# A change to a kernel

A Trainium2 kernel in Tile for eight cores. Each change is traced through the code before it is run; then its result is given, and at the end why.

## The reference

~~~python
import jax, jax.numpy as jnp
from jax import lax
import numpy as np
D_MODEL = 2048
BATCH = 1
SEQ = 256
DEPTH = 2
MLSTM_WIDTH = D_MODEL
MLSTM_HEADS = 4
MLSTM_HEAD_DIM = MLSTM_WIDTH // MLSTM_HEADS
CHUNK = 128
QK_CONV = 5
FGATE_BIAS_LO = 3.0
FGATE_BIAS_HI = 6.0
CONV_WIDTH = D_MODEL
CONV_KERNEL = 31
EPS = 1e-6
_SIZES = (MLSTM_WIDTH,) * 5 + (4 * MLSTM_HEADS,) + (CONV_WIDTH,) * 3 + (D_MODEL,) * 2
N_IN = int(sum(_SIZES))
_OFFSETS = tuple(int(o) for o in np.cumsum(_SIZES)[:-1])
GATE_OFFSET = 5 * MLSTM_WIDTH
kernel_name = "bidir_mlstm_conformer_conv_gated_hybrid"
def rms_norm(x, w):
    xf = x.astype(jnp.float32)
    y = xf * lax.rsqrt(jnp.mean(xf * xf, axis=-1, keepdims=True) + EPS)
    return (y * w.astype(jnp.float32)).astype(x.dtype)
def layer_norm(x, w, b):
    xf = x.astype(jnp.float32)
    mu = jnp.mean(xf, axis=-1, keepdims=True)
    var = jnp.mean(jnp.square(xf - mu), axis=-1, keepdims=True)
    y = (xf - mu) * lax.rsqrt(var + EPS)
    return (y * w.astype(jnp.float32) + b.astype(jnp.float32)).astype(x.dtype)
def depthwise_conv(x, w):
    K = w.shape[0]
    return lax.conv_general_dilated(
        x, w[:, None, :].astype(x.dtype), window_strides=(1,),
        padding=[(K // 2, K // 2)],
        dimension_numbers=("NWC", "WIO", "NWC"),
        feature_group_count=x.shape[-1])
def mlstm_chunkwise(q, k, v, log_i, log_f):
    N, H, S, dh = q.shape
    nc = S // CHUNK
    def to_chunks(t):
        t = t.reshape((N, H, nc, CHUNK) + t.shape[3:])
        return jnp.moveaxis(t, 2, 0)
    xs = tuple(to_chunks(t) for t in (q, k, v, log_i, log_f))
    causal_in_chunk = jnp.tril(jnp.ones((CHUNK, CHUNK), dtype=bool))
    def step(carry, inp):
        C, n, m = carry
        qj, kj, vj, ij, fj = inp
        g = jnp.cumsum(fj, axis=-1)
        a = g + m[..., None]
        D = g[..., :, None] - g[..., None, :] + ij[..., None, :]
        D = jnp.where(causal_in_chunk, D, -jnp.inf)
        m_row = jnp.maximum(a, jnp.max(D, axis=-1))
        w_intra = jnp.exp(D - m_row[..., None])
        w_inter = jnp.exp(a - m_row)
        s = jnp.einsum("nhld,nhsd->nhls", qj, kj) * w_intra
        num = (jnp.einsum("nhls,nhse->nhle", s, vj)
               + w_inter[..., None] * jnp.einsum("nhld,nhde->nhle", qj, C))
        den = jnp.sum(s, axis=-1) + w_inter * jnp.einsum("nhld,nhd->nhl", qj, n)
        h = num / jnp.maximum(jnp.abs(den), jnp.exp(-m_row))[..., None]
        G = g[..., -1]
        b = G[..., None] - g + ij
        m_new = jnp.maximum(G + m, jnp.max(b, axis=-1))
        wk = jnp.exp(b - m_new[..., None])[..., None] * kj
        decay = jnp.exp(G + m - m_new)
        C_new = decay[..., None, None] * C + jnp.einsum("nhsd,nhse->nhde", wk, vj)
        n_new = decay[..., None] * n + jnp.sum(wk, axis=2)
        return (C_new, n_new, m_new), h
    init = (jnp.zeros((N, H, dh, dh), jnp.float32),
            jnp.zeros((N, H, dh), jnp.float32),
            jnp.zeros((N, H), jnp.float32))
    _, hs = lax.scan(step, init, xs)
    return jnp.moveaxis(hs, 0, 2).reshape(N, H, S, dh)
def hybrid_layer(x, norm_w, w_in, b_in, qk_conv_w, mlstm_norm_w, w_a,
                 dw_w, dw_b, ln_w, ln_b, w_b, w_out):
    B, S, _ = x.shape
    H, dh = MLSTM_HEADS, MLSTM_HEAD_DIM
    f32 = jnp.float32
    hn = rms_norm(x, norm_w)
    u = jnp.einsum("bsd,dn->bsn", hn, w_in) + b_in
    q, k, v, o, z_a, gates, glu_a, glu_b, z_b, g_a, g_b = jnp.split(u, _OFFSETS, axis=-1)
    qk = jax.nn.silu(depthwise_conv(jnp.concatenate([q, k], axis=-1), qk_conv_w))
    q, k = jnp.split(qk, 2, axis=-1)
    def heads(t):
        return t.reshape(B, S, H, dh).transpose(0, 2, 1, 3).astype(f32)
    qh, kh, vh = heads(q), heads(k) * (dh ** -0.5), heads(v)
    gates = gates.astype(f32).reshape(B, S, 4, H).transpose(2, 0, 3, 1)
    i_fw, f_fw, i_bw, f_bw = gates[0], gates[1], gates[2], gates[3]
    flip = lambda t: jnp.flip(t, axis=2)
    both = lambda fw, bw: jnp.concatenate([fw, flip(bw)], axis=0)
    h2 = mlstm_chunkwise(both(qh, qh), both(kh, kh), both(vh, vh),
                         both(i_fw, i_bw), jax.nn.log_sigmoid(both(f_fw, f_bw)))
    ht = h2[:B] + flip(h2[B:])
    ht = jax.nn.sigmoid(heads(o)) * ht
    ht = ht * lax.rsqrt(jnp.mean(ht * ht, axis=-1, keepdims=True) + EPS)
    ya = ht.transpose(0, 2, 1, 3).reshape(B, S, MLSTM_WIDTH) * mlstm_norm_w.astype(f32)
    ya = ya.astype(x.dtype) * jax.nn.silu(z_a)
    y_a = jnp.einsum("bsw,wd->bsd", ya, w_a)
    c = glu_a * jax.nn.sigmoid(glu_b)
    c = depthwise_conv(c, dw_w) + dw_b
    c = jax.nn.silu(layer_norm(c, ln_w, ln_b)) * jax.nn.silu(z_b)
    y_b = jnp.einsum("bsw,wd->bsd", c, w_b)
    merged = jax.nn.sigmoid(g_a) * y_a + jax.nn.sigmoid(g_b) * y_b
    return x + jnp.einsum("bsd,de->bse", merged, w_out)
def setup_float32(seed: int = 0) -> dict:
    key = jax.random.key(0)
    ks = jax.random.split(key, 16)
    f32 = jnp.float32
    L, D, H = DEPTH, D_MODEL, MLSTM_HEADS
    nrm = lambda k, shape, scale: scale * jax.random.normal(k, shape, f32)
    x = nrm(ks[0], (BATCH, SEQ, D), 1.0)
    norm_w = 1.0 + nrm(ks[1], (L, D), 0.02)
    w_in = nrm(ks[2], (L, D, N_IN), D ** -0.5)
    b_in = nrm(ks[3], (L, N_IN), 0.02)
    f_bias = jnp.linspace(FGATE_BIAS_LO, FGATE_BIAS_HI, H, dtype=f32)
    b_in = b_in.at[:, GATE_OFFSET + H:GATE_OFFSET + 2 * H].add(f_bias)
    b_in = b_in.at[:, GATE_OFFSET + 3 * H:GATE_OFFSET + 4 * H].add(f_bias)
    qk_conv_w = nrm(ks[4], (L, QK_CONV, 2 * MLSTM_WIDTH), QK_CONV ** -0.5)
    mlstm_norm_w = 1.0 + nrm(ks[5], (L, MLSTM_WIDTH), 0.02)
    w_a = nrm(ks[6], (L, MLSTM_WIDTH, D), MLSTM_WIDTH ** -0.5)
    dw_w = nrm(ks[7], (L, CONV_KERNEL, CONV_WIDTH), CONV_KERNEL ** -0.5)
    dw_b = nrm(ks[8], (L, CONV_WIDTH), 0.02)
    ln_w = 1.0 + nrm(ks[9], (L, CONV_WIDTH), 0.02)
    ln_b = nrm(ks[10], (L, CONV_WIDTH), 0.02)
    w_b = nrm(ks[11], (L, CONV_WIDTH, D), CONV_WIDTH ** -0.5)
    w_out = nrm(ks[12], (L, D, D), D ** -0.5)
    final_norm_w = 1.0 + nrm(ks[13], (D,), 0.02)
    return {"x": x, "norm_w": norm_w, "w_in": w_in, "b_in": b_in,
            "qk_conv_w": qk_conv_w, "mlstm_norm_w": mlstm_norm_w, "w_a": w_a,
            "dw_w": dw_w, "dw_b": dw_b, "ln_w": ln_w, "ln_b": ln_b, "w_b": w_b,
            "w_out": w_out, "final_norm_w": final_norm_w}
def reference_float32(x, norm_w, w_in, b_in, qk_conv_w, mlstm_norm_w, w_a, dw_w, dw_b,
              ln_w, ln_b, w_b, w_out, final_norm_w):
    for l in range(DEPTH):
        x = hybrid_layer(x, norm_w[l], w_in[l], b_in[l], qk_conv_w[l], mlstm_norm_w[l],
                         w_a[l], dw_w[l], dw_b[l], ln_w[l], ln_b[l], w_b[l], w_out[l])
    return rms_norm(x, final_norm_w)
_drawn_inputs = setup_float32
def setup_float32(seed=0):
    import zlib
    import numpy as np
    out = dict(_drawn_inputs(seed))
    spreads = {}
    factors = {'norm_w': 3.038,
     'mlstm_norm_w': 6.278,
     'dw_b': 5.337,
     'ln_w': 8.0,
     'ln_b': 8.0,
     'final_norm_w': 2.778}
    for name, (base, spread) in spreads.items():
        noise = np.random.default_rng([zlib.crc32(name.encode()), seed]).standard_normal(out[name].shape)
        drawn = base * np.exp(spread * noise) if base else spread * noise
        out[name] = __import__('jax').numpy.asarray(drawn.astype(out[name].dtype))
    for name, factor in factors.items():
        out[name] = (out[name] * factor).astype(out[name].dtype)
    return out
def setup_inputs():
    return {k: jnp.asarray(v).astype(jnp.bfloat16) for k, v in setup_float32(0).items()}
def reference(**inputs):
    out = reference_float32(**{k: v.astype(jnp.float32) for k, v in inputs.items()})
    return jax.tree.map(lambda v: v.astype(jnp.bfloat16), out)
~~~

## The kernel

This version passes the check below. Parts that the changes do not touch are left out, as marked.

~~~python
import concourse.bass as bass
from concourse import mybir
from concourse.libnrt import (
    PhysicalAddress,
    get_dma_mask_from_physical,
    logical_to_physical_core_id,
)
BF = mybir.dt.bfloat16
F32 = mybir.dt.float32
AF = mybir.ActivationFunctionType
OP = mybir.AluOpType
AX = mybir.AxisListType
POOL = mybir.EngineType.Pool
L, S, D, KT = 2, 256, 2048, 16
HD = 512
EPS = 1e-6
GATE = 5 * D
NW = 6
# ... lines 19 to 21 left out
R_NW, R_B, R_QK, R_MW, R_DW, R_DB, R_LW, R_LB, R_FW = 0, 2, 22, 42, 44, 106, 108, 110, 112
NROW = 114
Q, K, V, O, ZA, GA_, GB_, ZB, MGA, MGB = range(10)
# ... lines 25 to 32 left out
def kernel(tc, ins, outs):
    nc = tc.nc
    out = outs[0][0]
    act, vec, pe, pool = nc.scalar, nc.vector, nc.tensor, nc.gpsimd
    from contextlib import ExitStack
    with ExitStack() as st:
        cp = st.enter_context(tc.sbuf_pool(name="c", bufs=1))
        wp = st.enter_context(tc.sbuf_pool(name="w", bufs=1))
        gp = st.enter_context(tc.sbuf_pool(name="g", bufs=1))
# ... lines 42 to 52 stand in the diff
        act.activation(warm[:], warm[:], AF.Tanh)
        onesb = cp.tile([128, 128], BF, name="onesb")
        vec.memset(onesb[:], 1.0)
# ... lines 56 to 64 stand in the diff
        prow = [cp.tile([NROW, 128], BF, name=f"prow{l}") for l in range(L)]
        vbr = [cp.tile([1, 272], BF, name=f"vbr{l}") for l in range(L)]
        def load_params(l, eng, pid, eng2, pid2):
            r = prow[l]
            off = pid * 256
            b = ins["b_in"][l]
            eng.dma_start(out=r[R_B:R_B + 10, :],
                          in_=b[0:5 * D].rearrange("(s n) -> s n", n=D)[:, bass.ds(off, 256)].rearrange("s (h c) -> s h c", c=128))
            eng.dma_start(out=r[R_B + 10:R_B + 20, :],
                          in_=b[5 * D + 16:].rearrange("(s n) -> s n", n=D)[:, bass.ds(off, 256)].rearrange("s (h c) -> s h c", c=128))
            eng.dma_start(out=r[R_QK:R_QK + 20, :],
                          in_=ins["qk_conv_w"][l].rearrange("t (s n) -> (t s) n", n=D)[:, bass.ds(off, 256)].rearrange("s (h c) -> s h c", c=128))
            eng.dma_start(out=vbr[l][:, 0:256], in_=b[bass.ds(off + V * D, 256)].rearrange("(o c) -> o c", o=1))
            eng.dma_start(out=vbr[l][:, 256:272], in_=b[GATE:GATE + 16].rearrange("(o c) -> o c", o=1))
            eng2.dma_start(out=r[R_DW:R_DW + 62, :], in_=ins["dw_w"][l].rearrange("k (h c) -> (k h) c", c=128))
            eng2.dma_start(out=r[R_DB:R_DB + 2, :], in_=ins["dw_b"][l].rearrange("(h c) -> h c", c=128))
            eng2.dma_start(out=r[R_NW:R_NW + 2, :], in_=ins["norm_w"][l][bass.ds(pid2 * 256, 256)].rearrange("(h c) -> h c", c=128))
            eng2.dma_start(out=r[R_MW:R_MW + 2, :], in_=ins["mlstm_norm_w"][l].rearrange("(h c) -> h c", c=128))
# ... lines 83 to 116 stand in the diff
        onesf = cp.tile([128, 128], F32, name="onesf")
        onesr = cp.tile([128, 128], FR, name="onesr")
        mask = cp.tile([128, 2, 2, 256], BF, name="mask")
        mhalf = cp.tile([128, 2], F32, name="mhalf")
# ... lines 121 to 123 left out
        vec.tensor_copy(identf[:], ident[:])
        def late_constants():
            vec.memset(mask[:], 0.0)
            pool.affine_select(out=up[:], in_=onesf[:], pattern=[[1, 128]], compare_op=OP.is_ge, fill=0.0, base=0, channel_multiplier=-1)
            pool.affine_select(out=lo[:], in_=onesf[:], pattern=[[-1, 128]], compare_op=OP.is_ge, fill=0.0, base=0, channel_multiplier=1)
            for t in range(2):
                pool.affine_select(out=mask[:, 0, t, :], in_=mask[:, 0, t, :], pattern=[[-1, 256]], compare_op=OP.is_ge, fill=-1e30, base=128 * t, channel_multiplier=1)
# ... lines 131 to 143 stand in the diff
            pe.transpose(pt[:], prow[l][:], ident[0:NROW, 0:NROW])
            p = cp.tile([128, NROW], F32, name=f"par{l}")
            ph = cp.tile([128, NROW], F32, name=f"parh{l}")
            pq = cp.tile([128, NROW], F32, name=f"parq{l}")
            vec.tensor_copy(p[:], pt[:])
            vec.tensor_scalar(ph[:], p[:], 0.5, None, op0=OP.mult)
            vec.tensor_scalar(pq[:], p[:], 0.25, None, op0=OP.mult)
            pv = psm.tile([128, 272], F32, name="small")
            pe.matmul(pv[:], lhsT=onesb[0:1, :], rhs=vbr[l][:], start=True, stop=True)
            vb = cp.tile([128, 272], F32, name=f"vbb{l}")
            vec.tensor_copy(vb[:], pv[:])
            par.append(p)
            parh.append(ph)
# ... lines 157 to 166 stand in the diff
            dt_ = F32 if exact else FR
            dg = sp.tile([128, n, 128], dt_, name="dg" + name)
            vec.tensor_tensor(dg[:], identf[:].unsqueeze(1).broadcast_to([128, n, 128]),
                              cols.unsqueeze(2).broadcast_to([128, n, 128]), op=OP.mult)
# ... lines 171 to 193 stand in the diff
        def rstd_bcast(rr):
# ... lines 195 to 201 stand in the diff
            pool.tensor_tensor(rr[:], rr[:], mhalf[:, 0:2], op=OP.pow)
            return rr
        def init_rest():
            make_params(0)
            for j in range(2):
                tp = psm.tile([128, 256], BF, name="small")
# ... lines 208 to 216 left out
        with tc.collective(replica_groups=GROUPS, shared_outs=shared, sems=26) as cc:
            sem_i = [0]
            def bc(dst, src, pat="R p f -> S p R f"):
                s = cc.sems[sem_i[0]]
                sem_i[0] += 1
                inc = cc.remote_dma_broadcast_einops(dst, src, remote_sem=s, repeat=pat)
                cc.wait_inc(s, inc, acquire=[dst])
            def pair(dst, src):
# ... lines 225 to 227 left out
                for arm in tc.SwitchCoreId([POOL], n=128):
                    peer = logical_to_physical_core_id(arm.logical ^ 1, arm.node_id_4)
                    pa = PhysicalAddress.from_phys(peer)
                    mask_ = get_dma_mask_from_physical(arm.pa.phys, peer)
                    assert n is None or n == mask_.bit_count()
                    n = mask_.bit_count()
                    cc.remote_dma(dst, src, remote_sem=s, pid=pa.pnc, routing_id=pa.rid, dma_engine_mask=mask_)
# ... lines 235 to 245 stand in the diff
                                      start=(first and i == 0), stop=(last and i == len(ks) - 1))
                    return m
                def proj(s):
                    ps = pacc.tile([128, 2, 256], F32, name="acc")
                    for j in range(2):
                        m = mm(ps[:, j, :], W[l][s], j, korder, xk, True, True)
                    load_w()
                    return ps
                accs = [pacc.tile([128, 256], F32, name="acc") for _ in range(4)]
# ... lines 255 to 262 stand in the diff
                    init_rest()
                else:
# ... lines 265 to 277 stand in the diff
                        act.activation(dst[:, j, :], u[:, j, :], func, bias=col(pb, R_B + 2 * s, j), scale=scale)
                cb = sp.tile([128, 2, 256], BF, name="cb")
                for j in range(2):
                    ub = sp.tile([128, 256], F32, name="ub", bufs=2)
                    ua = sp.tile([128, 256], F32, name="ua", bufs=2)
                    vec.tensor_tensor(ub[:], accs[2 * j][:], rb[:], op=OP.mult)
                    vec.tensor_tensor(ua[:], accs[2 * j + 1][:], rb[:], op=OP.mult)
# ... lines 285 to 290 stand in the diff
                    pv = pacc.tile([128, 272], F32, name="acc")
# ... lines 292 to 304 stand in the diff
                    for j in range(2):
                        i = si * 2 + j
                        a = sp.tile([128, 256], F32, name="qacc", bufs=2)
                        for tap in range(5):
                            wcol = col(P, R_QK + tap * 4 + si * 2, j)
                            sl = qkpad[i][:, tap:tap + 256]
                            if tap == 0:
                                vec.tensor_scalar(a[:], sl, wcol, None, op0=OP.mult)
                            else:
                                vec.scalar_tensor_tensor(a[:], sl, wcol, a[:], op0=OP.mult, op1=OP.add)
# ... lines 315 to 324 stand in the diff
                ab = sp.tile([128, 2, 2], F32, name="ab")
                vec.scalar_tensor_tensor(ab[:], ff, -1.0, ff, op0=OP.mult, op1=OP.max)
                act.activation(ab[:], ab[:], AF.Exp, scale=-1.0)
                act.activation(ab[:], ab[:], AF.Ln, bias=1.0)
                vec.scalar_tensor_tensor(lg[:], ff, 0.0, ab[:], op0=OP.min, op1=OP.subtract)
                pg = psm.tile([128, 4], F32, name="small")
# ... lines 331 to 353 left out
                for i in range(4):
                    act.activation(wt[:, i, :], am[:, i, :], AF.Exp, bias=mx[:, i:i + 1])
                sco = sp.tile([128, 2, 256], BF, name="sco")
                for t in range(2):
                    ps = psm.tile([128, 256], F32, name="small")
                    for j in range(2):
# ... lines 360 to 368 stand in the diff
                for d in range(2):
                    for t in range(2):
                        i = 2 * d + t
                        vec.scalar_tensor_tensor(wt[:, i, :], ssum[:, t, :], 1.0, wt[:, i, :], op0=OP.mult, op1=OP.mult, accum_out=den[:, i:i + 1])
# ... lines 373 to 379 left out
                ptp = psm.tile([128, 2, 256], BF, name="small")
# ... lines 381 to 385 left out
                ph_ = psm.tile([128, 2, 256], F32, name="small")
# ... lines 387 to 389 left out
                ht = sp.tile([128, 2, 256], F32, name="ht")
                vec.scalar_tensor_tensor(ht[:], to[:], 1.0, ph_[:], op0=OP.add, op1=OP.mult)
                hsq = sp.tile([128, 2, 256], BF, name="hsq")
                act.activation(hsq[:], ht[:], AF.Square)
                pst = psm.tile([128, 2], F32, name="small")
                for t in range(2):
                    for j in range(2):
                        pe.matmul(pst[:, t:t + 1], lhsT=hsq[:, j, t * 128:(t + 1) * 128], rhs=onesb[:, 0:1], start=(j == 0), stop=(j == 1))
# ... lines 398 to 443 stand in the diff
                vec.tensor_scalar(lst[:], lst[:], 1.0 / D, None, op0=OP.mult)
                mu, m2 = lst[:, 0:2], lst[:, 2:4]
                ls2 = sp.tile([128, 4], F32, name="ls2")
                vec.tensor_tensor(ls2[:, 0:2], mu, mu, op=OP.mult)
                vec.tensor_tensor(ls2[:, 0:2], m2, ls2[:, 0:2], op=OP.subtract)
                vec.tensor_scalar(ls2[:, 0:2], ls2[:, 0:2], 0.0, EPS, op0=OP.max, op1=OP.add)
# ... lines 450 to 460 stand in the diff
                    act.activation(tcv[:, j, :], cn[:, j, :], AF.Tanh, bias=col(PH, R_LB, j), scale=col(PH, R_LW, j))
# ... lines 462 to 531 stand in the diff
~~~

## The check

Each version is built for the chip and then run in the instruction-level simulator with its race detector on. The run must end, and the outputs must be finite and agree with the reference within bounds. A version can fail by a data race, a semaphore race, a deadlock, NaN or inf, wrong values, a read of memory that it has not written, or a refusal by the build. The simulator fills memory that was never written with NaN and refuses most reads of bytes that still belong to an earlier tile. Tile gives a tile its slot at its first write; tiles of one tag take their slots in the order in which the code first writes them, while other ready work may be reordered; a deadlock over slots is found when the kernel is built.

## Change 1, to the kernel above

~~~diff
--- before.py
+++ after.py
@@ -42,11 +42,6 @@
         sp = st.enter_context(tc.sbuf_pool(name="s", bufs=1))
         pacc = st.enter_context(tc.psum_pool(name="pacc", bufs=5))
         psm = st.enter_context(tc.psum_pool(name="psm", bufs=3))
-        pid_s = nc.sync.partition_id()
-        pid_g = nc.gpsimd.partition_id()
-        pid_a = nc.scalar.partition_id()
-        pid_v = nc.vector.partition_id()
-        head_v = nc.vector.snap(pid_v // 2)
         FR = mybir.dt.float32r
         warm = cp.tile([128, 1], F32, name="warm")
         vec.memset(warm[:], 0.0)
@@ -56,9 +51,11 @@
         ident = cp.tile([128, 128], BF, name="ident")
         pool.affine_select(out=ident[:], in_=onesb[:], pattern=[[-1, 128]], compare_op=OP.is_equal, fill=0.0, base=0, channel_multiplier=1)
         x = ins["x"][0]
-        xt = [sp.tile([128, D], BF, name=f"xt{t}") for t in range(2)]
-        for t in range(2):
-            nc.sync.dma_start(out=xt[t][:], in_=x[t * 128:(t + 1) * 128, :])
+        xt = [[sp.tile([128, D // 2], BF, name=f"xt{h}{t}") for t in range(2)] for h in range(2)]
+        def load_x(h):
+            for t, eng in ((0, nc.sync), (1, nc.scalar)):
+                eng.dma_start(out=xt[h][t][:], in_=x[t * 128:(t + 1) * 128, h * (D // 2):(h + 1) * (D // 2)])
+        load_x(0)
         nw0r = cp.tile([16, 128], BF, name="nw0r")
         nc.scalar.dma_start(out=nw0r[:], in_=ins["norm_w"][0].rearrange("(r c) -> r c", c=128))
         xo = cp.tile([128, 2, 256], BF, name="xo")
@@ -83,34 +80,49 @@
             eng2.dma_start(out=r[R_LW:R_LW + 2, :], in_=ins["ln_w"][l].rearrange("(h c) -> h c", c=128))
             eng2.dma_start(out=r[R_LB:R_LB + 2, :], in_=ins["ln_b"][l].rearrange("(h c) -> h c", c=128))
             eng2.dma_start(out=r[R_FW:R_FW + 2, :], in_=ins["final_norm_w"].rearrange("(h c) -> h c", c=128))
+        pid_s = nc.sync.partition_id()
+        pid_g = nc.gpsimd.partition_id()
+        pid_a = nc.scalar.partition_id()
+        pid_v = nc.vector.partition_id()
+        head_v = nc.vector.snap(pid_v // 2)
         ORDER = (GB_, GA_, V, Q, K, O, ZA, ZB, MGA, MGB, "w_a", "w_b", "w_out")
         W = [{}, {}]
-        LOADS = [(l, s) for l in range(L) for s in ORDER]
+        LOADS = [(l, s, h) for l in range(L) for s in ORDER for h in range(2)]
         li = [0]
-        def load_w(after=None):
-            if li[0] >= len(LOADS):
-                return
-            l, s = LOADS[li[0]]
-            li[0] += 1
-            w = wp.tile([128, KT, 272], BF, name="w", bufs=NW)
+        def load_half(l, s, h, after=None):
+            if s not in W[l]:
+                W[l][s] = wp.tile([128, KT, 272], BF, name="w", bufs=NW)
+            w = W[l][s]
             if isinstance(s, str):
                 src = ins[s][l].rearrange("(k p) n -> p k n", p=128)
             else:
                 src = ins["w_in"][l].rearrange("(k p) n -> p k n", p=128)[:, :, bass.ds(pid_s * 256 + sec_off(s), 256)]
-            ld = []
-            for h in range(2):
-                ld.append(nc.sync.dma_start(out=w[:, h * 8:(h + 1) * 8, 0:256], in_=src[:, h * 8:(h + 1) * 8, :]))
-            if s == V:
+            ld = [nc.sync.dma_start(out=w[:, h * 8:(h + 1) * 8, 0:256], in_=src[:, h * 8:(h + 1) * 8, :])]
+            if s == V and h == 1:
                 ld.append(nc.sync.dma_start(out=w[:, :, 256:272],
                                             in_=ins["w_in"][l].rearrange("(k p) n -> p k n", p=128)[:, :, GATE:GATE + 16]))
             if after is not None:
                 for d in ld:
                     tc.add_manual_dep(d.ins, after.ins.name, SYNC, reason="load order")
-            W[l][s] = w
-        for _ in range(3):
+        def load_w(after=None, halves=2):
+            for _ in range(halves):
+                if li[0] >= len(LOADS):
+                    return
+                load_half(*LOADS[li[0]], after)
+                li[0] += 1
+        load_half(0, GB_, 0)
+        load_x(1)
+        load_half(0, GA_, 0)
+        load_half(0, GB_, 1)
+        load_half(0, GA_, 1)
+        li[0] = 4
+        for _ in range(4):
             load_w()
         load_params(0, nc.scalar, pid_a, nc.gpsimd, pid_g)
-        nc.gpsimd.dma_start(out=xo[:], in_=x[:, bass.ds(pid_g * 256, 256)].rearrange("(t p) c -> p t c", p=128))
+        nc.sync.dma_start(out=xo[:], in_=x[:, bass.ds(pid_s * 256, 256)].rearrange("(t p) c -> p t c", p=128))
+        load_params(1, nc.sync, pid_s, nc.sync, pid_s)
+        fwr = cp.tile([1, 256], BF, name="fwr")
+        nc.sync.dma_start(out=fwr[:], in_=ins["final_norm_w"].rearrange("(o c) -> o c", o=1))
         identf = cp.tile([128, 128], F32, name="identf")
         up = cp.tile([128, 128], F32, name="up")
         lo = cp.tile([128, 128], F32, name="lo")
@@ -131,13 +143,13 @@
                 pool.affine_select(out=mask[:, 1, t, :], in_=mask[:, 1, t, :], pattern=[[1, 256]], compare_op=OP.is_ge, fill=-1e30, base=-128 * t, channel_multiplier=-1)
         def pairbuf(name):
             return [gp.tile([128, 8, 256], BF, name=f"{name}{j}") for j in range(2)]
-        gxj = [pairbuf(f"gx{l}") for l in range(L)]
         gxs = [gp.tile([128, 8, 2], F32, name=f"gxs{l}") for l in range(L)]
         gcs = [gp.tile([128, 8, 4], F32, name=f"gcs{l}") for l in range(L)]
         psx = [gp.tile([128, 2, 256], BF, name=f"psx{l}") for l in range(L)]
         hsx = [gp.tile([128, 2], F32, name=f"hsx{l}") for l in range(L)]
         gya, gc, gm = pairbuf("gya"), pairbuf("gc"), pairbuf("gm")
-        shared = [t[:] for t in gxj[0] + gxj[1] + gxs + gcs + psx + hsx + gya + gc + gm]
+        gxj = [pairbuf("gx"), gya]
+        shared = [t[:] for t in gxj[0] + gxs + gcs + psx + hsx + gya + gc + gm]
         par, parh, parq, vbb, dgc = [], [], [], [], []
         def make_params(l):
             pt = psm.tile([128, NROW], BF, name="small")
@@ -157,10 +169,16 @@
             parq.append(pq)
             vbb.append(vb)
         def make_diag(l):
-            d = cp.tile([128, 31, 128], BF, name="dgc")
-            pool.affine_select(out=d[:], in_=par[l][:, R_DW + 1:R_DW + 62:2].unsqueeze(2).broadcast_to([128, 31, 128]),
-                               pattern=[[0, 31], [-1, 128]], compare_op=OP.is_equal, fill=0.0, base=0, channel_multiplier=1)
-            dgc.append(d)
+            dd = []
+            for j in range(2):
+                for a, b_ in ((0, 16), (16, 31)):
+                    d = cp.tile([128, 16, 128], BF, name=f"dgc{j}{a}")
+                    n = b_ - a
+                    pool.affine_select(out=d[:, 0:n, :],
+                                       in_=par[l][:, R_DW + j + 2 * a:R_DW + j + 2 * b_ - 1:2].unsqueeze(2).broadcast_to([128, n, 128]),
+                                       pattern=[[0, n], [-1, 128]], compare_op=OP.is_equal, fill=0.0, base=0, channel_multiplier=1)
+                    dd.append(d)
+            dgc.append(dd)
         def col(t, r, j=0):
             return t[:, r + j:r + j + 1]
         def bcast(cols, n, name, exact=False):
@@ -171,23 +189,29 @@
             ps = psm.tile([128, n * 128], F32, name="small")
             pe.matmul(ps[:], lhsT=(onesf if exact else onesr)[:], rhs=dg[:].rearrange("p a b -> p (a b)"), start=True, stop=True)
             return ps
-        hn = cp.tile([128, KT, 256], BF, name="hn")
+        hnj = [cp.tile([128, 8, 256], BF, name=f"hn{j}") for j in range(2)]
+        xn = [cp.tile([128, 8, 256], BF, name=f"xn{j}") for j in range(2)]
         nwp = psm.tile([128, 16], BF, name="small")
         pe.transpose(nwp[:], nw0r[:], ident[0:16, 0:16])
         nw0 = cp.tile([128, 16], F32, name="nw0")
         vec.tensor_copy(nw0[:], nwp[:])
+        rs4 = cp.tile([128, 2, 2], F32, name="rs4")
+        rs0 = cp.tile([128, 2], F32, name="rs0")
         for k in range(KT):
+            h, kk = k // 8, k % 8
             tp = psm.tile([128, 256], BF, name="small")
             for t in range(2):
-                pe.transpose(tp[:, t * 128:(t + 1) * 128], xt[t][:, k * 128:(k + 1) * 128], ident[:])
-            if k % 2:
-                act.activation(hn[:, k, :], tp[:], AF.Copy, scale=nw0[:, k:k + 1])
+                pe.transpose(tp[:, t * 128:(t + 1) * 128], xt[h][t][:, kk * 128:(kk + 1) * 128], ident[:])
+            dst = hnj[k % 2][:, k // 2, :]
+            if k % 3 == 2:
+                act.activation(dst, tp[:], AF.Copy, scale=nw0[:, k:k + 1])
             else:
-                vec.tensor_scalar(hn[:, k, :], tp[:], nw0[:, k:k + 1], None, op0=OP.mult)
-        rs0 = cp.tile([128, 2], F32, name="rs0")
-        junk = sp.tile([128, D], BF, name="junk")
-        act.activation(junk[:], xt[0][:], AF.Square, accum_out=rs0[:, 0:1])
-        vec.scalar_tensor_tensor(junk[:], xt[1][:], 1.0, xt[1][:], op0=OP.mult, op1=OP.mult, accum_out=rs0[:, 1:2])
+                vec.tensor_scalar(dst, tp[:], nw0[:, k:k + 1], None, op0=OP.mult)
+        for h in range(2):
+            for t in range(2):
+                junk = sp.tile([128, D // 2], BF, name="junk", bufs=2)
+                act.activation(junk[:], xt[h][t][:], AF.Square, accum_out=rs4[:, h, t:t + 1])
+        vec.tensor_tensor(rs0[:], rs4[:, 0, :], rs4[:, 1, :], op=OP.add)
         cpadv = [cp.tile([128, 286], BF, name=f"cpad{j}") for j in range(2)]
         qkpad = [cp.tile([128, 260], BF, name=f"qkpad{i}") for i in range(4)]
         xres = cp.tile([128, 2, 256], F32, name="xres")
@@ -195,7 +219,9 @@
             prb = bcast(rr, 2, "r")
             rb = sp.tile([128, 256], F32, name="rb")
             vec.tensor_copy(rb[:], prb[:])
-            return rb
+            rbh = sp.tile([128, 256], BF, name="rbh")
+            act.activation(rbh[:], prb[:], AF.Copy)
+            return rb, rbh
         def rstd_of(sums):
             rr = sp.tile([128, 2], F32, name="rr")
             vec.tensor_scalar(rr[:], sums, 1.0 / D, EPS, op0=OP.mult, op1=OP.add)
@@ -235,11 +261,12 @@
                 cc.wait_inc(s, n, acquire=[dst])
             for l in range(L):
                 if l == 0:
-                    xk = lambda k: hn[:, k, :]
+                    xraw = hnj
                     korder = list(range(KT))
                 else:
-                    xk = lambda k: gxj[l - 1][k % 2][:, k // 2, :]
+                    xraw = gxj[l - 1]
                     korder = list(range(0, KT, 2)) + list(range(1, KT, 2))
+                xk = lambda k: xn[k % 2][:, k // 2, :]
                 def mm(ps, w, j, ks, src, first, last):
                     for i, k in enumerate(ks):
                         m = pe.matmul(ps, lhsT=w[:, k, j * 128:(j + 1) * 128], rhs=src(k),
@@ -255,8 +282,11 @@
                 order4 = [(GB_, 0), (GA_, 0), (GB_, 1), (GA_, 1)]
                 for h in range(2):
                     for (s, j), ps in zip(order4, accs):
-                        mm(ps[:], W[l][s], j, korder[8 * h:8 * h + 8], xk, h == 0, h == 1)
-                load_w()
+                        m = mm(ps[:], W[l][s], j, korder[8 * h:8 * h + 8], lambda k: xraw[k % 2][:, k // 2, :], h == 0, h == 1)
+                        if l and h and s == GB_ and j == 0:
+                            load_w(m)
+                if l == 0:
+                    load_w()
                 load_w()
                 if l == 0:
                     rr = rstd_of(rs0[:])
@@ -265,13 +295,8 @@
                     sums = sp.tile([128, 2], F32, name="sums")
                     vec.tensor_reduce(sums[:], gxs[l - 1][:].rearrange("p r c -> p c r"), axis=AX.X, op=OP.add)
                     rr = rstd_of(sums[:])
-                rb = rstd_bcast(rr[:])
+                rb, rbh = rstd_bcast(rr[:])
                 P, PH, PQ = par[l], parh[l], parq[l]
-                rb2 = rb[:].unsqueeze(1).broadcast_to([128, 2, 256])
-                def scaled(ps):
-                    t = sp.tile([128, 2, 256], F32, name="usc", bufs=2)
-                    vec.tensor_tensor(t[:], ps[:], rb2, op=OP.mult)
-                    return t
                 def biased(dst, u, s, scale=1.0, func=AF.Identity, pb=None):
                     pb = pb if pb is not None else P
                     for j in range(2):
@@ -285,6 +310,10 @@
                     act.activation(ub[:], ub[:], AF.Tanh, bias=col(PH, R_B + 2 * GB_, j), scale=0.5)
                     act.activation(ua[:], ua[:], AF.Identity, bias=col(PH, R_B + 2 * GA_, j), scale=0.5)
                     vec.scalar_tensor_tensor(cpadv[j][:, 15:271], ub[:], 1.0, ua[:], op0=OP.add, op1=OP.mult)
+                for hh in range(2):
+                    for j in range(2):
+                        vec.tensor_tensor(xn[j][:, 4 * hh:4 * hh + 4, :], xraw[j][:, 4 * hh:4 * hh + 4, :],
+                                          rbh[:].unsqueeze(1).broadcast_to([128, 4, 256]), op=OP.mult)
                 vt = sp.tile([128, 2, 256], BF, name="vt")
                 gt = sp.tile([128, 2, 4], F32, name="gt")
                 for t in range(2):
@@ -292,13 +321,13 @@
                     for i, k in enumerate(korder):
                         pe.matmul(pv[:], lhsT=xk(k)[:, t * 128:(t + 1) * 128], rhs=W[l][V][:, k, :], start=(i == 0), stop=(i == KT - 1))
                     vg = sp.tile([128, 16], F32, name="vg", bufs=2)
-                    vec.scalar_tensor_tensor(vg[:], pv[:, 256:272], rr[:, t:t + 1], vbb[l][:, 256:272], op0=OP.mult, op1=OP.add)
+                    vec.tensor_tensor(vg[:], pv[:, 256:272], vbb[l][:, 256:272], op=OP.add)
                     vec.tensor_copy(gt[:, t, :], vg[:, bass.ds(head_v, 4, step=4)])
-                    vec.scalar_tensor_tensor(vt[:, t, :], pv[:, 0:256], rr[:, t:t + 1], vbb[l][:, 0:256], op0=OP.mult, op1=OP.add)
+                    vec.tensor_tensor(vt[:, t, :], pv[:, 0:256], vbb[l][:, 0:256], op=OP.add)
                 load_w()
                 qk = [sp.tile([128, 256], BF, name=f"qk{i}") for i in range(4)]
                 for si, s in enumerate((Q, K)):
-                    u = scaled(proj(s))
+                    u = proj(s)
                     for j in range(2):
                         i = si * 2 + j
                         act.activation(qkpad[i][:, 2:258], u[:, j, :], AF.Identity, bias=col(P, R_B + 2 * s, j))
@@ -315,10 +344,13 @@
                         tq = sp.tile([128, 256], F32, name="tq", bufs=2)
                         act.activation(tq[:], a[:], AF.Tanh, scale=0.5)
                         vec.scalar_tensor_tensor(qk[i][:], tq[:], 1.0, a[:], op0=OP.add, op1=OP.mult)
-                pc = pacc.tile([128, 256], F32, name="acc")
-                for tap in range(31):
-                    pe.matmul(pc[:], lhsT=dgc[l][:, tap, :], rhs=cpadv[1][:, tap:tap + 256], start=(tap == 0), stop=(tap == 30))
-                act.activation(cb[:, 1, :], pc[:], AF.Identity, bias=col(P, R_DB, 1))
+                csq = sp.tile([128, 2, 256], BF, name="csq")
+                for j in range(2):
+                    pc = pacc.tile([128, 256], F32, name="acc")
+                    for tap in range(31):
+                        pe.matmul(pc[:], lhsT=dgc[l][2 * j + tap // 16][:, tap % 16, :], rhs=cpadv[j][:, tap:tap + 256], start=(tap == 0), stop=(tap == 30))
+                    act.activation(cb[:, j, :], pc[:], AF.Identity, bias=col(P, R_DB, j))
+                    act.activation(csq[:, j, :], cb[:, j, :], AF.Square)
                 lg = sp.tile([128, 2, 2], F32, name="lg")
                 fv = gt[:].rearrange("p t (d g) -> p d t g", g=2)
                 iv, ff = fv[:, :, :, 0], fv[:, :, :, 1]
@@ -360,9 +392,24 @@
                         pe.matmul(ps[:], lhsT=qk[j][:, t * 128:(t + 1) * 128], rhs=qk[2 + j][:], start=(j == 0), stop=(j == 1))
                     act.activation(sco[:, t, :], ps[:], AF.Copy, scale=0.25 * HD ** -0.5)
                 pair(psx[l][:], sco[:])
-                u = scaled(proj(O))
+                if l == 0:
+                    make_params(1)
+                    make_diag(1)
+                    pfw = psm.tile([128, 256], F32, name="small")
+                    pe.matmul(pfw[:], lhsT=onesb[0:1, :], rhs=fwr[:], start=True, stop=True)
+                    fwb = cp.tile([128, 256], F32, name="fwb")
+                    act.activation(fwb[:], pfw[:], AF.Copy, scale=0.5)
+                u = proj(O)
                 to = sp.tile([128, 2, 256], F32, name="to")
                 biased(to, u, O, 0.5, AF.Tanh, PH)
+                pst = psm.tile([128, 4], F32, name="small")
+                for qi, srcb in enumerate((cb, csq)):
+                    for t in range(2):
+                        for j in range(2):
+                            pe.matmul(pst[:, qi * 2 + t:qi * 2 + t + 1], lhsT=srcb[:, j, t * 128:(t + 1) * 128], rhs=onesb[:, 0:1], start=(j == 0), stop=(j == 1))
+                cst = sp.tile([128, 4], F32, name="cst")
+                vec.tensor_copy(cst[:], pst[:])
+                bc(gcs[l][:], cst[:])
                 ssum = sp.tile([128, 2, 256], F32, name="ssum")
                 vec.tensor_tensor(ssum[:], sco[:], psx[l][:], op=OP.add)
                 den = sp.tile([128, 4], F32, name="den")
@@ -398,46 +445,29 @@
                 hst = sp.tile([128, 2], F32, name="hst")
                 vec.tensor_copy(hst[:], pst[:])
                 pair(hsx[l][:], hst[:])
-                cacc = sp.tile([128, 256], F32, name="cacc")
-                for tap in range(31):
-                    wcol = col(P, R_DW + tap * 2, 0)
-                    sl = cpadv[0][:, tap:tap + 256]
-                    if tap == 0:
-                        vec.tensor_scalar(cacc[:], sl, wcol, col(P, R_DB, 0), op0=OP.mult, op1=OP.add)
-                    else:
-                        vec.scalar_tensor_tensor(cb[:, 0, :] if tap == 30 else cacc[:], sl, wcol, cacc[:], op0=OP.mult, op1=OP.add)
-                csq = sp.tile([128, 2, 256], BF, name="csq")
-                act.activation(csq[:], cb[:], AF.Square)
-                pst = psm.tile([128, 4], F32, name="small")
-                for qi, srcb in enumerate((cb, csq)):
-                    for t in range(2):
-                        for j in range(2):
-                            pe.matmul(pst[:, qi * 2 + t:qi * 2 + t + 1], lhsT=srcb[:, j, t * 128:(t + 1) * 128], rhs=onesb[:, 0:1], start=(j == 0), stop=(j == 1))
-                cst = sp.tile([128, 4], F32, name="cst")
-                vec.tensor_copy(cst[:], pst[:])
-                bc(gcs[l][:], cst[:])
-                u = scaled(proj(ZA))
+                u = proj(ZA)
                 za = sp.tile([128, 2, 256], F32, name="za")
-                tz = sp.tile([128, 2, 256], F32, name="tz")
+                tz = sp.tile([128, 2, 256], F32, name="xt00")
                 biased(za, u, ZA, 0.5, AF.Identity, PH)
                 biased(tz, u, ZA, 0.5, AF.Tanh, PH)
-                vec.scalar_tensor_tensor(za[:], tz[:], 1.0, za[:], op0=OP.add, op1=OP.mult)
-                u = scaled(proj(ZB))
+                for j in range(2):
+                    vec.tensor_scalar(za[:, j, :], za[:, j, :], col(P, R_MW, j), None, op0=OP.mult)
+                    vec.scalar_tensor_tensor(za[:, j, :], tz[:, j, :], 1.0, za[:, j, :], op0=OP.add, op1=OP.mult)
+                u = proj(ZB)
                 zb = sp.tile([128, 2, 256], F32, name="zb")
-                tzb = sp.tile([128, 2, 256], F32, name="tzb")
+                tzb = sp.tile([128, 2, 256], F32, name="xt01")
                 biased(zb, u, ZB, 0.25, AF.Identity, PQ)
                 biased(tzb, u, ZB, 0.5, AF.Tanh, PH)
                 vec.scalar_tensor_tensor(zb[:], tzb[:], 1.0, zb[:], op0=OP.add, op1=OP.mult)
                 hr = sp.tile([128, 2], F32, name="hr")
                 vec.tensor_tensor(hr[:], hst[:], hsx[l][:], op=OP.add)
-                vec.tensor_scalar(hr[:], hr[:], 0.25 / HD, EPS, op0=OP.mult, op1=OP.add)
+                vec.tensor_scalar(hr[:], hr[:], 1.0 / HD, 4 * EPS, op0=OP.mult, op1=OP.add)
                 pool.tensor_tensor(hr[:], hr[:], mhalf[:, 0:2], op=OP.pow)
-                vec.tensor_scalar(hr[:], hr[:], 0.5, None, op0=OP.mult)
                 phb = bcast(hr[:], 2, "h")
+                vec.tensor_tensor(ht[:], ht[:], za[:], op=OP.mult)
                 ya = sp.tile([128, 2, 256], BF, name="ya")
                 for j in range(2):
-                    vec.scalar_tensor_tensor(ht[:, j, :], ht[:, j, :], col(P, R_MW, j), phb[:], op0=OP.mult, op1=OP.mult)
-                    vec.tensor_tensor(ya[:, j, :], ht[:, j, :], za[:, j, :], op=OP.mult)
+                    vec.tensor_tensor(ya[:, j, :], ht[:, j, :], phb[:], op=OP.mult)
                     bc(gya[j][:], ya[:, j, :])
                 lst = sp.tile([128, 4], F32, name="lst")
                 vec.tensor_reduce(lst[:], gcs[l][:].rearrange("p r c -> p c r"), axis=AX.X, op=OP.add)
@@ -450,11 +480,11 @@
                 pool.tensor_tensor(ls2[:, 0:2], ls2[:, 0:2], mhalf[:, 0:2], op=OP.pow)
                 vec.scalar_tensor_tensor(ls2[:, 2:4], mu, -1.0, ls2[:, 0:2], op0=OP.mult, op1=OP.mult)
                 plb = bcast(ls2[:], 4, "l")
-                cn = sp.tile([128, 2, 256], F32, name="cn")
+                cn = sp.tile([128, 2, 256], F32, name="xt10")
                 vec.tensor_tensor(cn[:], cb[:], plb[:, 0:256].unsqueeze(1).broadcast_to([128, 2, 256]), op=OP.mult)
                 vec.tensor_tensor(cn[:], cn[:], plb[:, 256:512].unsqueeze(1).broadcast_to([128, 2, 256]), op=OP.add)
-                cv = sp.tile([128, 2, 256], F32, name="cv")
-                tcv = sp.tile([128, 2, 256], F32, name="tcv")
+                cv = sp.tile([128, 2, 256], F32, name="xt11")
+                tcv = sp.tile([128, 2, 256], F32, name="junk", bufs=2)
                 cf = sp.tile([128, 2, 256], BF, name="cf")
                 for j in range(2):
                     act.activation(cv[:, j, :], cn[:, j, :], AF.Identity, bias=col(P, R_LB, j), scale=col(P, R_LW, j))
@@ -462,70 +492,82 @@
                     vec.scalar_tensor_tensor(cv[:, j, :], tcv[:, j, :], 1.0, cv[:, j, :], op0=OP.add, op1=OP.mult)
                     vec.tensor_tensor(cf[:, j, :], cv[:, j, :], zb[:, j, :], op=OP.mult)
                     bc(gc[j][:], cf[:, j, :])
-                u = scaled(proj(MGA))
+                u = proj(MGA)
                 mga = sp.tile([128, 2, 256], F32, name="mga")
                 biased(mga, u, MGA, 0.5, AF.Tanh, PH)
-                u = scaled(proj(MGB))
+                u = proj(MGB)
                 mgb = sp.tile([128, 2, 256], F32, name="mgb")
                 biased(mgb, u, MGB, 0.5, AF.Tanh, PH)
-                if l == 0:
-                    load_params(1, nc.sync, pid_s, nc.sync, pid_s)
-                    make_params(1)
-                    make_diag(1)
                 jk = list(range(0, KT, 2)) + list(range(1, KT, 2))
                 mg = sp.tile([128, 2, 256], BF, name="mg")
-                for j in range(2):
-                    psa = pacc.tile([128, 256], F32, name="acc")
-                    mm(psa[:], W[l]["w_a"], j, jk, lambda k: gya[k % 2][:, k // 2, :], True, True)
-                    vec.scalar_tensor_tensor(mga[:, j, :], mga[:, j, :], 1.0, psa[:], op0=OP.add, op1=OP.mult)
-                    psb = pacc.tile([128, 256], F32, name="acc")
-                    mm(psb[:], W[l]["w_b"], j, jk, lambda k: gc[k % 2][:, k // 2, :], True, True)
-                    vec.scalar_tensor_tensor(mgb[:, j, :], mgb[:, j, :], 1.0, psb[:], op0=OP.add, op1=OP.mult)
+                psa, psb = [], []
+                for j in range(2):
+                    psa.append(pacc.tile([128, 256], F32, name="acc"))
+                    mm(psa[j][:], W[l]["w_a"], j, jk, lambda k: gya[k % 2][:, k // 2, :], True, True)
+                    vec.scalar_tensor_tensor(mga[:, j, :], mga[:, j, :], 1.0, psa[j][:], op0=OP.add, op1=OP.mult)
+                load_w(halves=1)
+                for j in range(2):
+                    psb.append(pacc.tile([128, 256], F32, name="acc"))
+                    mm(psb[j][:], W[l]["w_b"], j, jk, lambda k: gc[k % 2][:, k // 2, :], True, True)
+                    vec.scalar_tensor_tensor(mgb[:, j, :], mgb[:, j, :], 1.0, psb[j][:], op0=OP.add, op1=OP.mult)
                     vec.tensor_tensor(mg[:, j, :], mga[:, j, :], mgb[:, j, :], op=OP.add)
                     bc(gm[j][:], mg[:, j, :])
                 pso = [pacc.tile([128, 256], F32, name="acc") for _ in range(2)]
-                first_h = []
-                for h in range(2):
-                    for j in range(2):
-                        m = mm(pso[j][:], W[l]["w_out"], j, jk[8 * h:8 * h + 8], lambda k: gm[k % 2][:, k // 2, :], h == 0, h == 1)
-                        first_h.append(m)
-                load_w(first_h[2])
-                load_w(first_h[2])
-                xw = sp.tile([128, 2, 256], BF, name="xw")
-                xsq = sp.tile([128, 2, 256], BF, name="xsq")
-                ptf = psm.tile([128, 2, 256], BF, name="small") if l + 1 == L else None
-                xf = sp.tile([128, 2, 256], BF, name="xf") if l + 1 == L else None
-                for j in range(2):
-                    vec.scalar_tensor_tensor(xres[:, j, :], pso[j][:], 0.5, xres[:, j, :], op0=OP.mult, op1=OP.add)
-                    wcol = col(par[1], R_NW, j) if l + 1 < L else col(par[l], R_FW, j)
-                    vec.tensor_scalar(xw[:, j, :], xres[:, j, :], wcol, None, op0=OP.mult)
-                    act.activation(xsq[:, j, :], xres[:, j, :], AF.Square)
-                    if l + 1 < L:
+                gmk = lambda k: gm[k % 2][:, k // 2, :]
+                if l + 1 < L:
+                    first_h = []
+                    for h in range(2):
+                        for j in range(2):
+                            m = mm(pso[j][:], W[l]["w_out"], j, jk[8 * h:8 * h + 8], gmk, h == 0, h == 1)
+                            first_h.append(m)
+                    load_w(first_h[2], halves=3)
+                    xw = sp.tile([128, 2, 256], BF, name="xw")
+                    xsq = sp.tile([128, 2, 256], BF, name="xsq")
+                    for j in range(2):
+                        vec.scalar_tensor_tensor(xres[:, j, :], pso[j][:], 0.5, xres[:, j, :], op0=OP.mult, op1=OP.add)
+                        vec.tensor_scalar(xw[:, j, :], xres[:, j, :], col(par[l + 1], R_NW, j), None, op0=OP.mult)
                         bc(gxj[l][j][:], xw[:, j, :])
-                pst = psm.tile([128, 2], F32, name="small")
-                for t in range(2):
-                    for j in range(2):
-                        pe.matmul(pst[:, t:t + 1], lhsT=xsq[:, j, t * 128:(t + 1) * 128], rhs=onesb[:, 0:1], start=(j == 0), stop=(j == 1))
-                xst = sp.tile([128, 2], F32, name="xst")
-                vec.tensor_copy(xst[:], pst[:])
-                bc(gxs[l][:], xst[:])
-                if l + 1 < L:
-                    load_w()
-                else:
+                    for j in range(2):
+                        act.activation(xsq[:, j, :], xres[:, j, :], AF.Square)
+                    pst = psm.tile([128, 2], F32, name="small")
                     for t in range(2):
                         for j in range(2):
-                            pe.transpose(ptf[:, t, j * 128:(j + 1) * 128], xw[:, j, t * 128:(t + 1) * 128], ident[:])
-                        act.activation(xf[:, t, :], ptf[:, t, :], AF.Copy)
+                            pe.matmul(pst[:, t:t + 1], lhsT=xsq[:, j, t * 128:(t + 1) * 128], rhs=onesb[:, 0:1], start=(j == 0), stop=(j == 1))
+                    xst = sp.tile([128, 2], F32, name="xst")
+                    vec.tensor_copy(xst[:], pst[:])
+                    bc(gxs[l][:], xst[:])
+                    xhi = cp.tile([128, 2, 256], BF, name="xhi")
+                    xlo = cp.tile([128, 2, 256], BF, name="xlo")
+                    vec.tensor_copy(xhi[:], xres[:])
+                    vec.tensor_tensor(xlo[:], xres[:], xhi[:], op=OP.subtract)
+                    ident2 = cp.tile([128, 128], BF, name="ident2")
+                    vec.tensor_scalar(ident2[:], ident[:], 2.0, None, op0=OP.mult)
+                else:
+                    xst = sp.tile([128, 2], F32, name="xst")
+                    xf = sp.tile([128, 2, 256], BF, name="xf")
+                    xsq = sp.tile([128, 2, 256], BF, name="xsq")
+                    for t in range(2):
+                        ts_ = slice(t * 128, (t + 1) * 128)
+                        for i, src in enumerate((xhi, xlo)):
+                            for j in range(2):
+                                pe.matmul(pso[t][:, j * 128:(j + 1) * 128], lhsT=src[:, j, ts_], rhs=ident2[:], start=(i == 0), stop=False,
+                                          skip_group_check=True)
+                    for h in range(2):
+                        for t in range(2):
+                            ts_ = slice(t * 128, (t + 1) * 128)
+                            for i, k in enumerate(jk[8 * h:8 * h + 8]):
+                                pe.matmul(pso[t][:], lhsT=gmk(k)[:, ts_], rhs=W[l]["w_out"][:, k, 0:256], start=False, stop=(h == 1 and i == 7),
+                                          skip_group_check=True)
+                    for t in range(2):
+                        vec.tensor_tensor(xf[:, t, :], pso[t][:], fwb[:], op=OP.mult)
                         bc(gxj[l][t][:], xf[:, t, :])
+                        act.activation(xsq[:, t, :], pso[t][:], AF.Square, scale=0.5, accum_out=xst[:, t:t + 1])
+                    bc(gxs[l][:], xst[:])
                     sums = sp.tile([128, 2], F32, name="sums")
                     vec.tensor_reduce(sums[:], gxs[l][:].rearrange("p r c -> p c r"), axis=AX.X, op=OP.add)
                     rr = rstd_of(sums[:])
                     for t in range(2):
                         g = gxj[l][t]
-                        for hh in range(2):
-                            v_ = g[:, 4 * hh:4 * hh + 4, :]
-                            if hh:
-                                act.activation(v_, v_, AF.Copy, scale=rr[:, t:t + 1])
-                            else:
-                                vec.tensor_scalar(v_, v_, rr[:, t:t + 1], None, op0=OP.mult)
-                        nc.sync.dma_start(out=out[t * 128:(t + 1) * 128, :], in_=g[:].rearrange("p r c -> p (r c)"))
+                        act.activation(g[:, 6:8, :], g[:, 6:8, :], AF.Copy, scale=rr[:, t:t + 1])
+                        vec.tensor_scalar(g[:, 0:6, :], g[:, 0:6, :], rr[:, t:t + 1], None, op0=OP.mult)
+                        (nc.sync, nc.scalar)[t].dma_start(out=out[t * 128:(t + 1) * 128, :], in_=g[:].rearrange("p r c -> p (r c)"))
~~~

### Trace

**Step 1. Hunks in diff order.**
- The partition-id reads move down.
- `xt` becomes four [128,1024] BF tiles, loaded on two queues.
- `load_w` becomes `load_half` plus a counter of halves, on tag "w" with NW = 6. `xo`, layer-1 parameters and `fwr` load early on sync.
- `gxj = [pairbuf("gx"), gya]`, and `shared` shrinks to match.
- `make_diag` builds four [128,16,128] tiles.
- `hn` splits into `hnj`; `xn`, `rs4` and `rbh` are new.
- The GB/GA matmuls read `xraw`; all other projections read `xn`, and `scaled` is gone.
- Both halves of the long convolution run on PE. The `gcs` broadcast moves earlier.
- Several `sp` tiles take the tags "xt.." and "junk".
- The gate and norm algebra is rearranged.
- The w_a and w_b loops are split.
- The last layer builds its output token-major in `pso`, seeded from `xhi`, `xlo` and `ident2`.

**Step 2. Weight ring, six slots.** At the start the halves GB0, GA0, GB1, GA1 are loaded and `li[0] = 4`, which is exactly `(0, V, 0)`. Four `load_w` calls add V, Q, K, O, so six tiles are held.

After the GB/GA matmuls, ZA and ZB take those two slots. V then frees for MGA, Q for MGB, K for w_a, O for w_b, ZA for w_out, ZB for layer-1 GB, MGA for GA, and MGB for V.

`load_w(halves=1)` follows the w_a reads and starts layer-1 Q. `halves=3` finishes Q and loads K into w_b's slot. In layer 1, `load_w(m)` loads O into the slot w_out left, and the next call puts ZA into GB's. The last, w_out, is loaded in `proj(ZB)`. Every new tile follows the last read of the tile it replaces, so no slot cycle appears.

**Step 3. Does `gxj[1] = gya` let a fast core overwrite a slow core's `gya`?** A core sends `xf` only after matmuls over all of `gm`, including every peer's `gm[1]`. A peer's `mg[:, 1, :]` needs `mga[:, 1, :]`, which needs `psa[1]`. That matmul comes after `psa[0]` on PE, and the Trainium skill's TensorE page says matmuls complete in program order. The chain through `bc(gm[j][:], mg[:, j, :])` closes the question.

**Step 4. Diagonals and convolution.** For j=1, a=16 the slice runs from R_DW+33 to R_DW+62 exclusive in steps of 2, giving 15 columns for `n = 15`. Tap 30 reads tile 2j+1 at index 14, which is written; index 15 is never read. The layer-1 build comes after layer 0's convolution reads, so its slots can be released.

**Step 5. First writers of the new names.**
- `hnj[k % 2][:, k // 2, :]` covers eight rows in each tile over k = 0..15.
- The `xn` loop covers rows 0–3 and 4–7 for both j before V reads them.
- `rs4` is filled in all four places before the add.
- `fwb`, `xhi`, `xlo` and `ident2` are written in layer 0 and read in layer 1.
- `par[1]` exists after `make_params(1)`, ahead of `col(par[l + 1], R_NW, j)`.

**Step 6. Tags and space.** `tz`, `tzb`, `cn`, `cv` and `tcv` are 2048 bytes, the same as the `xt` and junk tiles, and come after their last reads. Growth from `dgc` and `xn` is about 16 KiB. It is offset by dropping one `gx` pair, `usc`, `cacc` and five separate tiles, so the total does not rise noticeably.

**Step 7. Algebra.** The old factor 0.5·(0.25·s/HD + EPS)^-½ equals (s/HD + 4·EPS)^-½, as now written. `hsq` is read from `ht` before `ht` is multiplied by `za`. The factor mlstm_norm moves into `za`. `pso` is meant to hold twice the new residual; `fwb` carries 0.5 and Square uses `scale=0.5`, which is consistent. The bf16 rounding of `rbh` is small.

**Step 8. Last layer: does the seed survive in `pso[t]`?** The tile is [128,256] F32, 1 KiB inside one 2 KiB bank. The deciding lines are:

`for i, src in enumerate((xhi, xlo)):` / `for j in range(2):` / `pe.matmul(pso[t][:, j * 128:(j + 1) * 128], ... start=(i == 0), stop=False, skip_group_check=True)`

For t=0, by hand:
- i=0, j=0, start: the bank's bits clear; columns 0–127 get 2·xhi and their bits are set.
- i=0, j=1, start: the PSUM page of the Trainium skill states that a first matmul clears the written-bits of the whole 2 KiB bank on the quadrants it writes, though not the data. All 128 partitions are written, so the bits of columns 0–127 are cleared. Columns 128–255 get 2·xhi and set bits.
- i=1, j=0, no start: the bits of columns 0–127 are clear, so 2·xlo overwrites 2·xhi.
- i=1, j=1, no start: the bits are set, so 2·xlo is added correctly.

The w_out matmuls then add over all 256 columns with every bit set. Columns 0–127 therefore hold 2·xlo + 2·merged·w_out, with the residual reduced to its rounding remainder. `skip_group_check=True` appears on these very calls, so a check on overlapping groups is not expected to stop them.

**Step 9. Do other shared banks have the same pattern?** In `proj`, the j=0 group ends before j=1 starts, and nothing accumulates into j=0 afterwards. The four `pst` columns also run each group to its end before the next start. Only the `pso` seed interleaves open groups.

**Step 10. What reaches the output.** `xf` multiplies `pso` by `fwb`, and the sums of squares come from the same bank. Half of each core's 256 channels lack x plus layer 0's contribution, an order-one loss, and the norm for every token shifts too. All numbers remain finite and all bytes were written.

**Step 11. Weighing.** The ring, the `gya` alias and the diagonal slices close. The cleared bits in step 8 occur on every schedule, because these writes to one tile stay in PE order. The forecast is that the run should end with finite outputs that differ from the reference. The remaining doubt is whether the simulator clears bits over the whole bank, as the chip does.

Verdict before the run: it gives wrong values (chance of passing: 9 in 100).

### Result

The version gave wrong values.

~~~text
AssertionError: relative error 5.161055e-01 > 2e-2
assert 0.5161055469980387 < 0.02
~~~

## Trying a fix

Step 8 found this fault: for `j == 1`, `start=(i == 0)` clears columns 0–127, so 2·xlo overwrites 2·xhi there. The message's 0.516 against the 2e-2 bound fits half of each core's channels losing their residual. Only the first seed matmul of each `pso[t]` may start.

~~~diff
--- before.py
+++ after.py
@@ -551,5 +551,5 @@
                         for i, src in enumerate((xhi, xlo)):
                             for j in range(2):
-                                pe.matmul(pso[t][:, j * 128:(j + 1) * 128], lhsT=src[:, j, ts_], rhs=ident2[:], start=(i == 0), stop=False,
+                                pe.matmul(pso[t][:, j * 128:(j + 1) * 128], lhsT=src[:, j, ts_], rhs=ident2[:], start=(i == 0 and j == 0), stop=False,
                                           skip_group_check=True)
                     for h in range(2):
~~~

The first seed matmul clears the bank, `j == 1` finds its bits clear and overwrites, and both `xlo` matmuls then add. Slots, bytes and instruction count stay the same. The new reliance is that the `j == 0` seed runs first; all four seeds wait on work of layer 0 and keep queue order on PE. A second value error in the rearranged algebra could still be hidden, though steps 7 and 9 recount cleanly. Chance of passing: 90 in 100.

The patched version passed the check.

The run confirms that one start per `pso[t]` cures the fault, and, since the whole check passed, that no second fault shows in it; the patched version was not run on a chip. The patch gives nothing up: the seeds stay on PE with no added order. It keeps `skip_group_check=True`, so that check does not guard these calls. The printed code shows no other place to mend.

## Why change 1 failed

The PSUM page of the Trainium skill gives the deciding rule: a matmul with start clears the written-bits, not the data, of the whole bank on each quadrant it writes, however few columns it covers. So slices of one bank and quadrant whose accumulations are open at once can have only one start among them, on the first matmul issued there.

Before the change, each `pso[j]` had one start group over all 256 columns, and `xres` was added by the vector engine after the sums were complete. A chip would be harmed as well: the page reports this overwrite as measured on trn2, with no error raised.

The trace in hindsight. The forecast of the trace was right, and step 8 decided it; the patched version changes only the start flag named there.

Recounted and sound: `li[0] = 4` is `(0, V, 0)`, the 15 columns 33 to 61, the 2048-byte tags, and the 4·EPS identity.

The results settle step 11's doubt about whole-bank clearing in the simulator, and step 8's expectation that, with `skip_group_check=True`, a check on overlapping groups would not stop these calls. Step 9's "Only the `pso` seed interleaves open groups" covers printed lines alone, since some matmul blocks are left out. The patched version supports the closures of steps 2 to 7 in the simulator.

To carry over. When a change seeds column slices of one PSUM bank with separate start matmuls and then accumulates onto them, list the start flags in issue order and check that no later start in that bank and quadrant falls before an earlier slice's next accumulation, above all where `skip_group_check=True` is set.
